# A change to a kernel

A Trainium2 kernel in Tile. Each change is traced through the code before it is run; then its result is given, and at the end why.

## The inputs

From the reference program:

~~~python
D_MODEL = 1024
BATCH = 1
SEQ = 1024
DEPTH = 1
DEC_BATCH = 1
DEC_SEQ = 32
PAST_LEN = 256
CHUNK = 64
GLA_HEADS = 4
GLA_DK = 64
GLA_DV = 128
GLA_LR = 16
GLA_GATE_TAU = 16.0
GDN_HEADS = 4
GDN_DK = 128
GDN_DV = 128
CONV_W = 4
GLA_QK = GLA_HEADS * GLA_DK
GLA_V = GLA_HEADS * GLA_DV
GDN_QK = GDN_HEADS * GDN_DK
GDN_V = GDN_HEADS * GDN_DV
GDN_QKV = 2 * GDN_QK + GDN_V
D_MIX = GLA_V + GDN_V
IN_SIZES = (GLA_QK, GLA_QK, GLA_V, GLA_LR, GLA_V, GDN_QKV, GDN_HEADS, GDN_HEADS, GDN_V)
N_IN = GLA_QK * 2 + GLA_V * 2 + GLA_LR + GDN_QKV + 2 * GDN_HEADS + GDN_V
PEER_HEADS = 8
PEER_QDIM = 256
PEER_HALF = PEER_QDIM // 2
N_KEYS = 128
N_EXPERTS = N_KEYS * N_KEYS
PEER_TOPK = 16
PEER_BLOCK = 256
NORM_EPS = 1e-6
kernel_name = "hymba_gla_gdn_peer_stream_step"
_drawn_inputs = setup_inputs
def setup_inputs(seed: int = 0) -> dict:
    key = jax.random.key(seed)
    ks = jax.random.split(key, 24)
    f32 = jnp.float32
    nrm = lambda k, shape, scale: jax.random.normal(k, shape, f32) * scale
    dt = jnp.exp(jax.random.uniform(ks[12], (DEPTH, GDN_HEADS), f32, math.log(1e-3), math.log(1e-1)))
    return {
        "x_prompt": nrm(ks[0], (BATCH, SEQ, D_MODEL), 1.0),
        "x_sample": nrm(ks[1], (DEC_BATCH, DEC_SEQ, D_MODEL), 1.0),
        "state_gla": nrm(ks[2], (DEPTH, DEC_BATCH, GLA_HEADS, GLA_DK, GLA_DV), 0.1),
        "state_gdn": nrm(ks[3], (DEPTH, DEC_BATCH, GDN_HEADS, GDN_DK, GDN_DV), 0.1),
        "state_gdn_conv": nrm(ks[4], (DEPTH, DEC_BATCH, CONV_W - 1, GDN_QKV), 1.0),
        "norm_mix_w": 1.0 + nrm(ks[5], (DEPTH, D_MODEL), 0.02),
        "w_in": nrm(ks[6], (DEPTH, D_MODEL, N_IN), D_MODEL ** -0.5),
        "gla_w_gk2": nrm(ks[7], (DEPTH, GLA_LR, GLA_QK), GLA_LR ** -0.5),
        "gla_b_gk": nrm(ks[8], (DEPTH, GLA_QK), 0.1),
        "gla_norm_w": 1.0 + nrm(ks[9], (DEPTH, GLA_DV), 0.02),
        "gdn_conv_w": nrm(ks[10], (DEPTH, CONV_W, GDN_QKV), CONV_W ** -0.5),
        "gdn_a_log": jnp.log(jax.random.uniform(ks[11], (DEPTH, GDN_HEADS), f32, 1.0, 16.0)),
        "gdn_dt_bias": jnp.log(jnp.expm1(dt)),
        "gdn_norm_w": 1.0 + nrm(ks[13], (DEPTH, GDN_DV), 0.02),
        "w_out": nrm(ks[14], (DEPTH, D_MIX, D_MODEL), D_MIX ** -0.5),
        "norm_ffn_w": 1.0 + nrm(ks[15], (DEPTH, D_MODEL), 0.02),
        "peer_wq": nrm(ks[16], (DEPTH, D_MODEL, PEER_HEADS * PEER_QDIM), D_MODEL ** -0.5),
        "peer_k1": nrm(ks[17], (DEPTH, PEER_HEADS, N_KEYS, PEER_HALF), PEER_HALF ** -0.5),
        "peer_k2": nrm(ks[18], (DEPTH, PEER_HEADS, N_KEYS, PEER_HALF), PEER_HALF ** -0.5),
        "peer_u": nrm(ks[19], (DEPTH, N_EXPERTS, D_MODEL), D_MODEL ** -0.5),
        "peer_v": nrm(ks[20], (DEPTH, N_EXPERTS, D_MODEL), D_MODEL ** -0.5),
        "norm_final_w": 1.0 + nrm(ks[21], (D_MODEL,), 0.02),
    }
def setup_inputs(seed=0):
    import zlib
    import numpy as np
    out = dict(_drawn_inputs(seed))
    spreads = {}
    factors = {'gla_norm_w': 6.87,
     'gdn_norm_w': 7.304,
     'norm_ffn_w': 8.0,
     'peer_wq': 4.343,
     'peer_k1': 4.385,
     'peer_k2': 4.439,
     'peer_u': 4.698,
     'peer_v': 4.214,
     'norm_final_w': 2.745}
    for name, (base, spread) in spreads.items():
        noise = np.random.default_rng([zlib.crc32(name.encode()), seed]).standard_normal(out[name].shape)
        drawn = base * np.exp(spread * noise) if base else spread * noise
        out[name] = __import__('jax').numpy.asarray(drawn.astype(out[name].dtype))
    for name, factor in factors.items():
        out[name] = (out[name] * factor).astype(out[name].dtype)
    return out
~~~

## The kernel

This version passes the check below. Parts that the changes do not touch are left out, as marked.

~~~python
from contextlib import ExitStack, nullcontext
from itertools import chain
import numpy as np
import concourse.bass as bass
import concourse.tile as tile
from concourse import mybir
from concourse._compat import with_exitstack
from concourse.masks import make_identity
F32 = mybir.dt.float32
F32R = mybir.dt.float32r
I32 = mybir.dt.int32
U8 = mybir.dt.uint8
U16 = mybir.dt.uint16
BF16 = mybir.dt.bfloat16
AF = mybir.ActivationFunctionType
ALU = mybir.AluOpType
AX = mybir.AxisListType
P = 128
D = 1024
KB = D // P
SEQ = 1024
DEC = 32
NT = SEQ // P
EPS = 1e-6
NEG = -3.0e38
TOPK = 16
NCAND = 50
LENS = [16, 8, 5, 4, 3, 2, 2, 2]
OFFS = [0, 16, 24, 29, 33, 36, 38, 40, 42, 43, 44, 45, 46, 47, 48, 49]
PROJ = [[0, 1, "S"], [2, 3, 4], [5, 6, 7]]
GROUPS = [[0], [1, "S"], [2, 3], [4, 5], [6, 7]]
DENSE = [3, 4, 5, 6, "S"]
HALVES = [9, 8]
CB = 4
OB = 2
SB = {"s_w2k_128": 9, "s_w1k_256": 4, "s_w1k_64": 6, "s_qh": 2}
COMING = {1: [0, 1], 2: [2, 3]}
CP = 2
BGN = [0, 0, 14, 14, 14, 14, 14, 14, 14]
GORD = [3, "S", 4, 5, 6]
GN = 3
WB = 2
UB = 3
VB = 5
NG = NT + 1 - len(DENSE)
WDB = 3
EARLY = [0, 1, 2]
SP0 = 2
W2 = 10
TM = 4
GT = 32
def bc(ap, shape):
    return ap.to_broadcast(shape)
@with_exitstack
def layer_kernel(ctx: ExitStack, tc: tile.TileContext, A: dict):
    nc = tc.nc
    mm = nc.tensor.matmul
    const = ctx.enter_context(tc.tile_pool(name="const", bufs=1))
    dram = ctx.enter_context(tc.tile_pool(name="dram", bufs=1, space=bass.MemoryType.DRAM))
    psum = ctx.enter_context(tc.tile_pool(name="psum", bufs=1, space=bass.MemoryType.PSUM))
    gs = ctx.enter_context(tc.tile_pool(name="gs", bufs=1, side="right"))
    rctx = ExitStack()
    rt = rctx.enter_context(tc.tile_pool(name="rt", bufs=1))
    mctx = ExitStack()
    mc = mctx.enter_context(tc.tile_pool(name="mc", bufs=1))
    mx = mctx.enter_context(tc.tile_pool(name="mx", bufs=1))
    nbank = [0]
    def bank(name, stream=None):
        if stream is None:
            nbank[0] += 1
            stream = ("rt", "gla", "rt", "gla", "gdA", "gdB")[nbank[0] % 6]
        return psum.tile([P, 512], F32, name=name, tag=stream, bufs=1 if stream in ("gdA", "gdB") else 2)
    def mixer_tables():
        tc.keep_in_program_order(nc.scalar.preload_act_table_set("natural_log_exp_and_others"))
    mixer_tables()
    ident = const.tile([P, P], F32, name="ident")
    make_identity(nc, ident)
    ones = const.tile([P, P], F32, name="ones")
    nc.gpsimd.memset(ones, 1.0)
    eps = const.tile([P, 1], F32, name="eps")
    nc.vector.memset(eps, EPS)
    tri = mc.tile([P, P], F32, name="tri")
    nc.gpsimd.memset(tri, 1.0)
    nc.gpsimd.affine_select(out=tri, in_=tri, pattern=[[1, P]], base=0, channel_multiplier=-1,
                            compare_op=ALU.is_ge, fill=0.0)
    stc = mc.tile([P, P], F32, name="stc")
    nc.gpsimd.memset(stc, 1.0)
    nc.gpsimd.affine_select(out=stc, in_=stc, pattern=[[-1, P]], base=-1, channel_multiplier=1,
                            compare_op=ALU.is_ge, fill=0.0)
    iota128 = const.tile([P, P], F32, name="iota128")
    nc.gpsimd.iota(iota128, pattern=[[1, P]], base=0, channel_multiplier=0,
                   allow_small_or_imprecise_dtypes=True)
    offs = const.tile([P, 15], F32, name="offs")
    for q in range(15):
        nc.gpsimd.memset(offs[:, q:q + 1], float(OFFS[q + 1]))
    noffs = const.tile([P, 15], F32, name="noffs")
    nc.vector.tensor_scalar(noffs, offs, -1.0, 1.0, op0=ALU.mult, op1=ALU.add)
    def row_bcast(name, src, n, pool):
        t = pool.tile([P, n], F32, name=name)
        nc.sync.dma_start(t, bass.AP(tensor=src.tensor, offset=src.offset, ap=[[0, P], [1, n]]))
        return t
    def ntok(t):
        return DEC if t == "S" else P
    xres, h2d, xdram = {}, {}, {}
    MD = sum(ntok(t) for t in DENSE)
    dcol = {t: i * P for i, t in enumerate(DENSE)}
    h2Td = dram.tile([P, KB, MD], F32, name="h2Td")
    where, d_sm, d_qk, d_cv, d_tm = {}, [], [], [], []
    for g, ts in enumerate(PROJ):
        for i, t in enumerate(ts):
            where[t] = g, i
        n = i * P + ntok(t)
        d_sm.append(dram.tile([64, n], F32, name=f"d_sm{g}"))
        d_qk.append(dram.tile([P, 4, n], F32, name=f"d_qk{g}"))
        d_cv.append(dram.tile([P, 12, n], F32, name=f"d_cv{g}"))
        d_tm.append(dram.tile([3, n, 512], F32, name=f"d_tm{g}"))
    gd = dram.tile([P, P // CB, MD // GT, CB * GT], F32, name="gd")
    def rms_scale(x, n, pool):
        ss = pool.tile([P, 1], F32, name="rs_ss", bufs=3)
        if pool.name == "rt":
            junk = rt.tile([P, D], BF16, name="rs_junk", tag="T")
        elif pool.name == "dv":
            junk = dn.tile([P, D], BF16, name="rs_junk", tag="w", bufs=3)
        else:
            junk = gp.tile([P, D], F32, name="rs_junk", tag="vg", bufs=VB)
        nc.scalar.activation(junk[:n], x, AF.Square, accum_out=ss[:n])
        return inverse_rms(ss, n, pool)
    def inverse_rms(ss, n, pool):
        r = pool.tile([P, 1], F32, name="rs_r", bufs=3)
        nc.scalar.activation(r[:n], ss[:n], AF.Ln, bias=eps[:n], scale=1.0 / D)
        nc.scalar.activation(r[:n], r[:n], AF.Exp, scale=-0.5)
        return r
    def transpose_rows(dst, off, src, n, halves=(0, 1), stream=None):
        for half in halves:
            p = bank("ptr", stream)
            for j in range(4):
                b = (half * 4 + j if len(halves) == 2 else j) * P
                nc.tensor.transpose(p[:, j * P:j * P + n], src[:n, b:b + P],
                                    ident[:n, :n])
            nc.scalar.copy(dst[:, half * 4:half * 4 + 4, off:off + n],
                           p.rearrange("p (j t) -> p j t", j=4)[:, :, :n])
    def col(t):
        return SEQ if t == "S" else t * P
    def split(hi, lo, x):
        nc.scalar.copy(hi, x)
        nc.vector.tensor_tensor(lo, x, hi.bitcast(F32), op=ALU.subtract)
        return hi, lo
    def mm3(out, a, b, first, last, **kw):
        mm(out, a[0], b[0], start=first, stop=False, **kw)
        mm(out, a[1], b[0], start=False, stop=False, **kw)
        mm(out, a[0], b[1], start=False, stop=last, **kw)
    aA, egA, nrA = [], [], []
    for g, ts in enumerate(PROJ):
        aA.append(mc.tile([P, len(ts), 4], F32, name=f"aA{g}"))
        egA.append(mc.tile([P, len(ts), 12], F32, name=f"egA{g}"))
        nrA.append(mc.tile([P, len(ts), 20], F32, name=f"nrA{g}"))
    def pieces(g):
        ts = PROJ[g]
        nf = sum(t != "S" for t in ts)
        return [(0, nf, P)] + [(nf, nf + 1, DEC)] * (nf < len(ts))
    def frame_gates(g, p1, smT, dtb, nexa):
        ni = len(PROJ[g])
        a, eg = aA[g], egA[g]
        sm = p1.tile([P, ni, 8], F32, name="sm")
# ... lines 165 to 167 left out
        for i0, i1, n in pieces(g):
# ... lines 169 to 173 left out
        x = p1.tile(S3, F32, name="gx")
        nc.vector.tensor_tensor(x, sm[:, :, 0:4], bc(dtb[:, None, :], S3), op=ALU.add)
        e = p1.tile(S3, F32, name="ge")
        nc.vector.scalar_tensor_tensor(e, x, -1.0, x, op0=ALU.mult, op1=ALU.min)
        nc.scalar.activation(e, e, AF.Exp)
        ib = p1.tile(S3, F32, name="ib")
# ... lines 180 to 193 left out
    def frame_norms(g, p1, ss, ib):
        ni = len(PROJ[g])
        nr = nrA[g]
        for i0, i1, n in pieces(g):
            nc.vector.tensor_scalar(ss[:n, i0:i1], ss[:n, i0:i1], EPS, None, op0=ALU.add)
        ln = p1.tile([P, ni, 8], F32, name="lnn")
# ... lines 200 to 208 left out
    def project(g):
        tiles = PROJ[g]
        ni = len(tiles)
        N = (ni - 1) * P + ntok(tiles[-1])
        first, last = g == 0, g == len(PROJ) - 1
        sample = tiles[-1] == "S"
        streams = ("pv", "pv", "gla", "gla", "rt", "gdA", "gdB") if first else ("pv",)
        turn = [0]
        def pbank(name):
            turn[0] += 1
            return bank(name, streams[turn[0] % len(streams)])
        xin = []
        for t in tiles:
            x = rt.tile([P, D], F32, name="x", tag="xr", bufs=2)
            nc.sync.dma_start(x[:ntok(t)], A["xs"] if t == "S" else A["xp"][t * P:(t + 1) * P, :])
            xin.append(x)
            if t == tiles[0]:
                nmix = rt.tile([P, D], F32, name="nmix", tag="wqb", bufs=4)
                nc.sync.dma_start(nmix, bass.AP(tensor=A["nmix"].tensor, offset=A["nmix"].offset, ap=[[0, P], [1, D]]))
        hh = p1.tile([P, KB, 3 * P], F32R, name="hh")
        hl = p1.tile([P, KB, 3 * P], F32R, name="hl")
        def chunk(src):
            w = rt.tile(list(src.shape), F32, name="w", tag="wqb", bufs=4)
            nc.sync.dma_start(w, src)
            wh = p1.tile(list(src.shape), F32R, name="wh", tag="wh", bufs=WB)
            wl = p1.tile(list(src.shape), F32R, name="wl", tag="wl", bufs=WB)
            return split(wh, wl, w)
        for i, t in enumerate(tiles):
            n, x = ntok(t), xin[i]
            ss = p1.tile([P, 1], F32, name="ss", bufs=2)
            junk = rt.tile([P, D], BF16, name="rs_junk", tag="T")
# ... lines 240 to 252 left out
        def by_channel(src):
            p = pbank("pcm")
            for kh in range(2):
                w = chunk(src[kh])
                for a, b in ((w[0], hh), (w[0], hl), (w[1], hh)):
                    for k in range(4):
                        mm(p[:, :N], a[:, k], b[:, kh * 4 + k, :N], start=b is hh and a is w[0] and kh + k == 0,
                           stop=a is w[1] and kh * 4 + k == KB - 1)
            return p
        def row_tile():
            return p1.tile([P, 3 * P], F32, name="row", bufs=2)
        if first:
            cw = pk["cw"] = p1.tile([P, 12, 4], F32, name="cw")
            nc.sync.dma_start(cw, A["convw"])
            pk["gw"] = p1.tile([P, 2, P], F32, name="gw")
# ... lines 268 to 270 left out
            pk["hist"] = p1.tile([P, 12, 3], F32, name="hist")
            nc.vector.memset(pk["hist"], 0.0)
            pk["tails"] = p1.tile([P, 12, 3], F32, name="tails")
# ... lines 274 to 285 left out
        ss = p1.tile([P, ni, 8], F32, name="ssn")
# ... lines 287 to 289 left out
        def norms():
            b, sq = sqs.pop(0)
            pn = bank("pn", "rt")
            for i, t in enumerate(tiles):
                n, o = ntok(t), i * P + (3 if t == "S" else 0)
                mm(pn[:n, i:i + 1], sq[:, o:o + n], ones[:, 0:1], start=True, stop=True)
            for i0, i1, n in pieces(g):
                nc.scalar.copy(ss[:n, i0:i1, b], pn[:n, i0:i1])
            if b == 7:
                frame_norms(g, p1, ss, ib)
        for u in range(16):
# ... lines 301 to 311 left out
            L = N + 3 if sample else N
            ci = p1.tile([P, 3 * P + 3], F32, name="ci", bufs=1)
# ... lines 314 to 327 left out
            if b < 8:
                sq = p1.tile([P, 3 * P], F32, name="sq", bufs=1)
# ... lines 330 to 335 left out
        for u in range(6):
# ... lines 337 to 351 left out
            for i, t in enumerate(tiles):
                n = ntok(t)
                o = p1.tile([P, 256], F32, name="o", bufs=OB)
# ... lines 355 to 369 left out
    def inputs(t):
        n = ntok(t)
        g, c0 = where[t][0], where[t][1] * P
        sml = mtile(t, [64, n], "sml", bufs=2)
        nc.sync.dma_start(sml, d_sm[g][:, c0:c0 + n])
        nc.vector.memset(sml[32:33], 1.0)
        qk = mtile(t, [P, 4, n], "qk", bufs=2)
        nc.sync.dma_start(qk, d_qk[g][:, :, c0:c0 + n])
        cv = mtile(t, [P, 12, n], "cv", bufs=2)
        nc.sync.dma_start(cv, d_cv[g][:, :, c0:c0 + n])
        mixT[t] = rt.tile([P, KB, n], F32, name="mixT", tag="mixS" if t == "S" else "mixT", bufs=1 if t == "S" else 3)
        return gdn_free(t, cv), gla(t, qk, sml[:33])
    def by_token(t, c):
        n = ntok(t)
        g, c0 = where[t][0], where[t][1] * P
        x = mx.tile([P, 512], F32, name=f"tm{c}", tag="tm", bufs=TM)
        nc.sync.dma_start(x[:n], d_tm[g][c, c0:c0 + n, :])
        return x
    def mtile(t, shape, name, tag=None, bufs=1):
        if t != "S":
            return mx.tile(shape, F32, name=name, tag=tag or name, bufs=bufs)
        tag = "s_" + (f"{tag}_{int(np.prod(shape[1:]))}" if tag in ("w1k", "w2k") else name)
        return sp.tile(shape, F32, name=name, tag=tag, bufs=SB.get(tag, 1))
    def out_proj(tiles):
        for t in tiles:
            xres[t] = rt.tile([P, D], F32, name="xr", bufs=2)
            nc.sync.dma_start(xres[t][:ntok(t)], A["xs"] if t == "S" else A["xp"][t * P:(t + 1) * P, :])
        for half in range(8):
            w = rt.tile([P, KB, P], F32, name="wch", tag="wqb", bufs=4)
# ... lines 399 to 407 left out
        for t in tiles:
            n = ntok(t)
            xdram[t] = dram.tile([n, D], F32, name=f"xd_{t}")
            nc.sync.dma_start(xdram[t], xres[t][:n])
    def route(tiles):
        offs = {}
        N = 0
# ... lines 415 to 417 left out
        h2T = rt.tile([P, KB, N], F32, name="h2T", bufs=1)
        nffn = rt.tile([P, D], F32, name="nffn", tag="wqb", bufs=4)
        nc.sync.dma_start(nffn, bass.AP(tensor=A["nffn"].tensor, offset=A["nffn"].offset, ap=[[0, P], [1, D]]))
        for t in tiles:
# ... lines 422 to 428 left out
            else:
                h2d[t] = dram.tile([n, D], F32, name=f"h2d_{t}")
                nc.sync.dma_start(h2d[t], h2[:n])
        vt = {t: rt.tile([P, 16, 16], F32, name="vt", bufs=2) for t in tiles}
        it = {t: rt.tile([P, 16, 16], U16, name="it", bufs=2) for t in tiles}
        for b in range(16):
            w = rt.tile([P, KB + 1, P], F32, name="wqb", tag="wqb", bufs=4)
# ... lines 436 to 439 left out
            qb = rt.tile([P, N], F32, name="qb", bufs=2)
# ... lines 441 to 445 left out
            for i, t in enumerate(tiles):
                n = ntok(t)
                sc = rt.tile([P, P], F32, name="sc", bufs=2)
                nc.scalar.copy(sc[:n], ps[:n, i * P:(i + 1) * P])
                sc2 = rt.tile([P, P], F32, name="sc2", bufs=2)
# ... lines 451 to 461 left out
    def routing(tiles):
        yield from out_proj(tiles)
        yield from route(tiles)
    def gla(t, qk, glrT):
# ... lines 466 to 468 left out
        if t == "S":
            S = mtile(t, [P, 2, P], "s1_S", tag="w1k", bufs=8)
            nc.sync.dma_start(S, A["sgla"].rearrange("(c two) d e -> (two d) c e", two=2))
        else:
            S = S1["P"]
# ... lines 474 to 485 left out
        G = mtile(t, [P, 2, n], "G", tag="w1k", bufs=8)
# ... lines 487 to 502 left out
        for lv in range(-1, n.bit_length() - 1):
            if lv < 0:
                qh, kh = qk[:, 0:2], qk[:, 2:4]
            else:
                s = 1 << lv
                E = mtile(t, [P, 2, n], "E", tag="w1k", bufs=8)
# ... lines 509 to 542 left out
        mix = head_norm(n, oh, None, g1, sp.tile([P, 512], F32, name="s_mix") if t == "S" else None)
        yield None
        pS = bank("pgs", st)
# ... lines 546 to 555 left out
    def head_norm(n, o, rq, gate, mix=None):
        which = "A" if rq is None else "B"
        if mix is None:
            mix = mx.tile([P, 512], F32, name="mix")
        ss = mx.tile([P, 4], F32, name="hn_ss" + which, bufs=1)
        junk = mx.tile([P, P], F32, name="hn_junk" + which)
# ... lines 562 to 574 left out
    def gdn_free(t, cv):
# ... lines 576 to 593 left out
        LT = mtile(t, [P, 4, n], "LT", tag="w2k", bufs=W2)
# ... lines 595 to 601 left out
        QK = mtile(t, [P, 4, n], "QK", tag="w2k", bufs=W2)
        nc.vector.tensor_tensor(QK[:n], pq[:n, :4 * n].rearrange("p (h t) -> p h t", h=4), dec[:n], op=ALU.mult)
        def v3(p):
            return p[:n, :4 * n].rearrange("p (h t) -> p h t", h=4)
        X = mtile(t, [P, 4, n], "X", tag="w2k", bufs=W2)
        XT = mtile(t, [P, 4, n], "XT", tag="w2k", bufs=W2)
        idb = bc(ident[:n, None, :n], [n, 4, n])
        nlv = n.bit_length() - 1
        for lv in range(nlv):
            if lv == 0:
                ML = mtile(t, [P, 4, n], "ML", tag="w2k", bufs=W2)
# ... lines 613 to 625 left out
            nc.vector.tensor_tensor(T1[:n], v3(p1), bc(lmt[:n, lv, None, :n], [n, 4, n]), op=ALU.mult)
            def blk(x, half):
                return x.rearrange("p (b x) -> p b x", x=2 * s)[:, :, half * s:(half + 1) * s]
            def upd(x, p, half):
                xv = x[:n].rearrange("p h (b x) -> p (h b) x", x=2 * s)[:, :, half * s:(half + 1) * s]
                nc.vector.tensor_tensor(xv, xv, p[:n, :2 * n].rearrange("p (c x) -> p c x", x=s), op=ALU.subtract)
# ... lines 632 to 645 left out
    def gdn_state(t):
        n = ntok(t)
        if t == "S":
            S = mx.tile([P, 4, P], F32, name="s2_S", tag="w2k", bufs=W2)
            nc.sync.dma_start(S, A["sgdn"].rearrange("h d e -> d h e"))
        else:
            S = S2["P"]
# ... lines 653 to 659 left out
        kt = mx.tile(H4, F32, name="kt", tag="w2k", bufs=W2)
# ... lines 661 to 665 left out
        vy = mx.tile(H4, F32, name="vy", tag="w2k", bufs=W2)
# ... lines 667 to 677 left out
        py = bank("py", "gdB")
        for h in range(4):
            mm(py[:n, h * P:(h + 1) * P], XT[:n, h, :], ry[:n, h, :], start=True, stop=True)
        z = mx.tile(H4, F32, name="z", tag="w2k", bufs=W2)
        nc.vector.tensor_tensor(z[:n], py[:n].rearrange("p (h d) -> p h d", h=4), bc(nbr2[:n, :, None], [n, 4, P]),
                                op=ALU.mult)
        zd = mx.tile(H4, F32, name="zd", tag="w2k", bufs=W2)
# ... lines 685 to 689 left out
        o = mx.tile([P, 512], F32, name="od", tag="w2k", bufs=W2)
# ... lines 691 to 711 left out
    def select(t, vt, it, h0=0, h1=8):
        n, H = ntok(t), h1 - h0
        hs = slice(h0, h1)
        v4 = vt.rearrange("p (h two) k -> p h two k", two=2)[:n, hs]
        i4 = it.rearrange("p (h two) k -> p h two k", two=2)[:n, hs]
        ca = rt.tile([P, 8, NCAND], F32, name="ca")
# ... lines 718 to 722 left out
        scv = rt.tile([P, 8, 16], F32, name="scv")
        pos = rt.tile([P, 8, 16], U16, name="pos")
        yield None
        for h in range(H):
            ca2 = rt.tile([P, NCAND], F32, name="ca2", bufs=2)
# ... lines 728 to 735 left out
        posf = rt.tile([P, 8, 16], F32, name="posf")[:n, :H]
        nc.vector.tensor_copy(posf, pos[:n, :H])
        S3 = [n, H, 16]
        M = rt.tile([P, 15, P], U8, name="M")[:n, :, :H * 16]
# ... lines 740 to 743 left out
        if h0 == 0:
            pool = rt if t in DENSE else gs
            picked[t] = [rt.tile([P, P], U16, name="i1", bufs=len(DENSE)), rt.tile([P, P], U16, name="i2", bufs=len(DENSE)),
                         pool.tile([P, P], F32, name="gate", bufs=len(DENSE) if t in DENSE else NG)]
        i1, i2, g3 = [x.rearrange("p (h k) -> p h k", h=8)[:n, hs] for x in picked[t][:3]]
        nc.scalar.copy(i1, bc(i4[:, :, 0, 0:1], S3))
        base = rt.tile([P, 8, 16], F32, name="base")[:n, :H]
# ... lines 751 to 758 left out
        q2 = rt.tile([P, 8, 16], U16, name="q2")[:n, :H]
        nc.vector.scalar_tensor_tensor(q2, posf, float(OFFS[8]), base, op0=ALU.is_lt, op1=ALU.mult)
        T = rt.tile([P, 8, 16, 8], U16, name="T")[:n, :H]
        nc.scalar.copy(T, bc(i4[:, :, 1, None, 0:8], [n, H, 16, 8]))
        for w in (8, 4, 2, 1):
            bit = rt.tile([P, 8, 16], U16, name="bit", bufs=2)[:n, :H]
            nc.vector.tensor_scalar(bit, q2, w, None, op0=ALU.bitwise_and)
            nc.vector.copy_predicated(T[:, :, :, 0:w], bc(bit[:, :, :, None], [n, H, 16, w]),
                                      bc(i4[:, :, 1, None, 8:16], [n, H, 16, 8]) if w == 8 else T[:, :, :, w:2 * w])
        nc.scalar.copy(i2, T[:, :, :, 0])
        if t not in DENSE:
            row_numbers(t, hs)
        yield None
        nc.vector.tensor_tensor(g3, sc, bc(sc[:, :, 0:1], S3), op=ALU.subtract)
        nc.scalar.activation(g3, g3, AF.Exp)
        gsum = rt.tile([P, 8], F32, name="gsum")[:n, :H]
        nc.vector.tensor_reduce(out=gsum, in_=g3, axis=AX.X, op=ALU.add)
        nc.vector.reciprocal(gsum, gsum)
        nc.vector.tensor_tensor(g3, g3, bc(gsum[:, :, None], S3), op=ALU.mult)
        yield None
        if h1 == 8:
            sel[t] = picked[t] if t in DENSE else prepare_rows(t)
    def selecting(wait=False):
        while chosen or (wait and running[0]):
            if chosen:
                yield from select(*chosen.pop(0))
            else:
                yield None
    def mark_end():
        running[0] = False
        yield None
    def gate_matrix(t):
        i1, i2, gate = sel[t]
        n = ntok(t)
        ff = gx.tile([P, 2, P], F32, name="ff")
        nc.scalar.copy(ff[:n, 0, :], i1[:n])
        nc.scalar.copy(ff[:n, 1, :], i2[:n])
        p = bank("pgt", "gla")
        for i, x in enumerate((ff[:n, 0, :], ff[:n, 1, :], gate[:n])):
            nc.tensor.transpose(p[:, i * n:(i + 1) * n], x, ident[:n, :n])
        fw = gx.tile([P, 3, P], F32, name="gmf")
        nc.scalar.copy(fw[:, :, :n], p[:, :3 * n].rearrange("p (a t) -> p a t", a=3))
        f1, f2, gT = [fw[:, i, :] for i in range(3)]
        for ch in range(n // GT):
            st = gx.tile([P, P, GT], F32, name="gst", bufs=2)
            for q in range(GT // 4):
                t0 = ch * GT + q * 4
                Aq = gx.tile([P, 4, P], F32, name="gA", tag="gab", bufs=6)
                Bq = gx.tile([P, 4, P], F32, name="gB", tag="gab", bufs=6)
                nc.vector.tensor_tensor(Bq, bc(iota128[:, None, :], [P, 4, P]), bc(f2[:, t0:t0 + 4, None], [P, 4, P]),
                                        op=ALU.is_equal)
                nc.vector.tensor_tensor(Aq, bc(iota128[:, None, :], [P, 4, P]), bc(f1[:, t0:t0 + 4, None], [P, 4, P]),
                                        op=ALU.is_equal)
                for j in range(4):
                    nc.scalar.activation(Aq[:, j, :], Aq[:, j, :], AF.Copy, scale=gT[:, t0 + j:t0 + j + 1])
                pm = bank("pgm", ("gla", "gdA", "gla", "gdB")[q % 4])
                for j in range(4):
                    mm(pm[:, j * P:(j + 1) * P], Aq[:, j, :], Bq[:, j, :], start=True, stop=True)
                nc.scalar.copy(st[:, :, q * 4:q * 4 + 4].rearrange("p i t -> p t i"),
                               pm.rearrange("p (t i) -> p t i", t=4))
                yield None
            nc.sync.dma_start(gd[:, :, dcol[t] // GT + ch, :], st.rearrange("p (g c) t -> p g (c t)", c=CB))
    def dense_in():
        M = MD
        hl = dn.tile([P, KB, M], F32R, name="hl")
        hh = dn.tile([P, KB, M], F32R, name="hh")
        hp = []
        for kb in range(KB):
            hx = dn.tile([P, M], F32, name="hx", tag="w", bufs=3)
            nc.sync.dma_start(hx, h2Td[:, kb, :])
            hp.append(split(hh[:, kb, :], hl[:, kb, :], hx))
        return hp
    def dense(hp):
        M = MD
        MF = M - DEC
        DQ = D // 4
        whole = DENSE[:-1]
        pS = bank("pS", "gdB")
        vrows = A["v"].rearrange("(a b) d -> b a d", b=P)
        for j in range(P // CB):
            G = dv.tile([P, M // GT, CB, GT], F32, name="G", bufs=2)
            if j > 0:
                nc.sync.dma_start(G, gd[:, j].rearrange("p c (b f) -> p c b f", b=CB))
            ws, vs = [], []
            for b in range(CB):
                blk = j * CB + b
                ux = dv.tile([P, KB, P], F32, name="ux", tag="vx", bufs=4)
                (nc.scalar if blk < 1 else nc.sync).dma_start(ux, A["ut"][blk])
                uh = dv.tile([P, KB, P], F32R, name="uh", bufs=2)
                ul = dv.tile([P, KB, P], F32R, name="ul", bufs=2)
                with tc.high_priority() if blk < 1 else nullcontext():
                    u = split(uh, ul, ux)
                w = dn.tile([P, M], F32, name="w", bufs=3)
                f = 0
                for nf in HALVES:
                    cs = slice(f * GT, (f + nf) * GT)
                    f += nf
                    pD = bank("pD", "rt")
                    for kb in range(KB):
                        mm3(pD[:, :nf * GT], (u[0][:, kb, :], u[1][:, kb, :]), [x[:, cs] for x in hp[kb]],
                            kb == 0, kb == KB - 1)
                    nc.scalar.activation(w[:, cs], pD[:, :nf * GT], AF.Gelu_apprx_tanh)
                if blk == P - 1:
                    mixer_tables()
                if j == 0 and b == 0:
                    nc.sync.dma_start(G, gd[:, j].rearrange("p c (b f) -> p c b f", b=CB))
                w3 = w.rearrange("p (c f) -> p c f", f=GT)
                nc.vector.tensor_tensor(w3, w3, G[:, :, b, :], op=ALU.mult)
                wh = dv.tile([P, MF], F32R, name="wh", bufs=CB)
                wl = dv.tile([P, MF], F32R, name="wl", bufs=CB)
                ws.append(split(wh, wl, w[:, :MF]))
                vx = dv.tile([P, D], F32, name="vx", tag="vx", bufs=4)
                nc.sync.dma_start(vx, vrows[blk])
                vh = dv.tile([P, D], F32R, name="vh", bufs=CB)
                vl = dv.tile([P, D], F32R, name="vl", bufs=CB)
                vs.append(split(vh, vl, vx))
                for c in range(4):
                    mm(pS[c * DEC:(c + 1) * DEC, :DQ], w[:, MF:], vx[:, c * DQ:(c + 1) * DQ], start=blk == 0,
                       stop=blk == P - 1, tile_position=(0, c * DEC), skip_group_check=True)
            if j == 0:
                acc = [dv.tile([P, D], F32, name=f"acc{t}") for t in whole]
                accS = dv.tile([P, DQ], F32, name="accS")
                for t, a in zip(whole, acc):
                    nc.sync.dma_start(a, xdram[t])
                for c in range(4):
                    nc.sync.dma_start(accS[c * DEC:(c + 1) * DEC, :], xdram["S"][:, c * DQ:(c + 1) * DQ])
            for ti in range(len(whole)):
                for half in range(2):
                    p = bank("pV", ("gla", ("gla", "gdA")[ti % 2])[half])
                    cs = slice(half * 512, (half + 1) * 512)
                    ts_ = slice(ti * P, (ti + 1) * P)
                    for b in range(CB):
                        mm3(p, [x[:, ts_] for x in ws[b]], [x[:, cs] for x in vs[b]], b == 0, b == CB - 1)
                    nc.vector.tensor_tensor(acc[ti][:, cs], acc[ti][:, cs], p, op=ALU.add)
        nf = dv.tile([P, D], F32, name="nfD", tag="vx", bufs=4)
        load_nfin(nf)
        def whole_norm(ti):
            final_norm(acc[ti], dv, nf)
            nc.sync.dma_start(A["yp"][whole[ti] * P:(whole[ti] + 1) * P, :], acc[ti])
        def short_norm():
            sq = dn.tile([P, 2, P], F32, name="sq", tag="w", bufs=3)
            nc.vector.tensor_tensor(accS, accS, pS[:, :DQ], op=ALU.add)
            ss = dv.tile([P, 1], F32, name="rs_ss", bufs=3)
            nc.scalar.activation(sq.rearrange("p a b -> p (a b)"), accS, AF.Square, accum_out=ss)
            part = sq[:, 0, :DEC]
            nc.vector.tensor_reduce(out=part, in_=ident.rearrange("p (c t) -> p t c", c=4), axis=AX.X, op=ALU.add)
            fold = sq[:, 1, :]
            nc.vector.tensor_copy(fold.rearrange("p (c t) -> p c t", c=4), bc(part[:, None, :], [P, 4, DEC]))
            pn = bank("pn", "gdA")
            mm(pn[:, 0:1], fold, ss, start=True, stop=True)
            r = inverse_rms(pn[:, 0:1], P, dv)
            nfS = dn.tile([P, DQ], F32, name="nfS", tag="w", bufs=3)
            for c in range(4):
                nc.sync.dma_start(nfS[c * DEC:(c + 1) * DEC], bass.AP(
                    tensor=A["nfin"].tensor, offset=A["nfin"].offset + c * DQ, ap=[[0, DEC], [1, DQ]]))
            nc.vector.scalar_tensor_tensor(accS, accS, r, nfS, op0=ALU.mult, op1=ALU.mult)
            for c in range(4):
                nc.sync.dma_start(A["ys"][:, c * DQ:(c + 1) * DQ], accS[c * DEC:(c + 1) * DEC, :])
        whole_norm(0)
        short_norm()
        for ti in range(1, len(whole)):
            whole_norm(ti)
    def load_nfin(dst):
        nc.sync.dma_start(dst, bass.AP(tensor=A["nfin"].tensor, offset=A["nfin"].offset, ap=[[0, P], [1, D]]))
    def final_norm(x, pool, nf):
        r = rms_scale(x, P, pool)
        nc.vector.scalar_tensor_tensor(x, x, r, nf, op0=ALU.mult, op1=ALU.mult)
    def idx_of(ap):
        return bass.IndirectOffsetOnAxis(ap=ap, axis=0)
    def row_numbers(t, hs):
        if hs.start == 0:
            picked[t] += [rt.tile([P, P], F32, name="ef"), gs.tile([P, P], I32, name="ei", bufs=NG)]
        i1, i2, _, ef, ei = [x[:, hs.start * 16:hs.stop * 16] for x in picked[t]]
        nc.vector.scalar_tensor_tensor(ef, i1, 128.0, i2, op0=ALU.mult, op1=ALU.add)
        nc.vector.tensor_copy(ei, ef)
    def prepare_rows(t):
        _, _, gate, ef, ei = picked[t]
        eiT = gs.tile([P, P], I32, name="eiT", bufs=NG)
        pe = bank("pe", "rt")
        nc.tensor.transpose(pe[:, :P], ef, ident)
        nc.vector.tensor_copy(eiT, pe[:, :P])
        return ei, eiT, gate
    def u_phase(t, ei, eiT, gate):
        act = gs.tile([P, P], F32, name="act", bufs=2)
        h2 = ge.tile([P, D], F32, name="h2", bufs=1)
        nc.sync.dma_start(h2, h2d[t])
        yield None
        for k in range(P):
            e = t == 0 or k % 4 < 3
            g = (ge if e else gp).tile([P, D], F32, name="ug", bufs=UB if e else 1)
            nc.gpsimd.indirect_dma_start(out=g, out_offset=None, in_=A["u"], in_offset=idx_of(ei[:, k:k + 1]))
            nc.vector.scalar_tensor_tensor(g, g, 1.0, h2, op0=ALU.mult, op1=ALU.mult,
                                           accum_out=act[:, k:k + 1])
            yield None
        with tc.high_priority():
            nc.scalar.activation(act, act, AF.Gelu_apprx_tanh)
            if t in EARLY:
                mixer_tables()
            nc.vector.tensor_tensor(act, act, gate, op=ALU.mult)
            wT = gs.tile([P, P], F32, name="wT", bufs=2)
            pw = bank("pw", "pv")
            nc.tensor.transpose(pw[:, :P], act, ident)
            nc.scalar.copy(wT, pw[:, :P])
        ready[t] = eiT, wT
    def v_phase(t, more):
        eiT, wT = ready[t]
        pv = [bank("pv0", "pv"), bank("pv1", "pv")]
        W4 = wT.rearrange("p (c r) -> p c r", c=4)
        for r in range(32):
            wd = gp.tile([P, 4, 32], F32, name="wd", bufs=WDB)
            nc.vector.scalar_tensor_tensor(wd, bc(iota128[:, None, :32], [P, 4, 32]), float(r),
                                           bc(W4[:, :, r:r + 1], [P, 4, 32]), op0=ALU.is_equal, op1=ALU.mult)
            vs = []
            for c in range(4):
                tok = c * 32 + r
                if more and (r % 2 or c % 2):
                    g = ge.tile([P, D], F32, name="ug", bufs=UB) if c < 3 else gp.tile([P, D], F32, name="ug", bufs=1)
                else:
                    g = gp.tile([P, D], F32, name="vg", bufs=VB)
                nc.gpsimd.indirect_dma_start(out=g, out_offset=None, in_=A["v"],
                                             in_offset=idx_of(eiT[:, tok:tok + 1]))
                vs.append(g)
                yield None
            def product(half, c):
                return mm(pv[half][c * 32:(c + 1) * 32, :], wd[:, c, :], vs[c][:, half * 512:(half + 1) * 512],
                          start=(r == 0), stop=(r == 31), tile_position=(0, c * 32), skip_group_check=True)
            with tc.issue_after(product(0, 3).ins):
                for half in range(2):
                    for c in range(3 + half):
                        product(half, c)
        x = gp.tile([P, D], F32, name="xf", tag="vg", bufs=VB)
        nc.sync.dma_start(x, xdram[t])
        for half in range(2):
            cs = slice(half * 512, (half + 1) * 512)
            nc.vector.tensor_tensor(x[:, cs], x[:, cs], pv[half], op=ALU.add)
        nf = gp.tile([P, D], F32, name="nf", tag="vg", bufs=VB)
        load_nfin(nf)
        final_norm(x, gp, nf)
        nc.sync.dma_start(A["yp"][t * P:(t + 1) * P, :], x)
    def urgent(gen):
        while True:
            with tc.high_priority():
                if next(gen, 0) == 0:
                    return
            yield None
    def some(gen, n, pace=1):
        while n is None or n > 0:
            for _ in range(pace):
                if next(gen, 0) == 0:
                    return
            n = n and n - 1
            yield None
    def values(t, more):
        return urgent(v_phase(t, more))
    def weave(*gens):
        gens = [g for g in gens if g is not None]
        while gens:
            for g in list(gens):
                if next(g, 0) == 0:
                    gens.remove(g)
    ready = {}
    p1ctx = ExitStack()
    p1 = p1ctx.enter_context(tc.tile_pool(name="p1", bufs=1))
    spctx = ExitStack()
    sp = spctx.enter_context(tc.tile_pool(name="sp", bufs=1, side="right"))
    weave(project(0))
    lmt = mc.tile([P, 7, P], BF16, name="lmt")
    lm0 = mc.tile([P, P], F32, name="lm0")
    lmw = mc.tile([P, P], F32, name="lmw", tag="eps2")
    lmu = mc.tile([P, 8, P], U8, name="lmu")
    nc.gpsimd.memset(lmt, 1.0)
    for i in range(7):
        s = 1 << i
        nb = P // (2 * s)
        lm = lm0 if i == 0 else lmw
        nc.gpsimd.memset(lm, 1.0)
        for dst, pats in ((lm, (([[-2 * s, nb], [0, 2], [0, s]], 0, 1),
                                ([[2 * s, nb], [0, 2], [0, s]], s - 1, -1),
# ... lines 1037 to 1041 left out
            for pat, base, cm in pats:
                nc.gpsimd.affine_select(out=v, in_=v, pattern=pat, base=base, channel_multiplier=cm,
                                        compare_op=ALU.is_ge, fill=0.0)
        nc.vector.tensor_copy(lmu[:, i, :], lm)
    nc.vector.tensor_copy(lmu[:, 7, :], ident)
    gk2 = mc.tile([33, 256], F32, name="gk2")
    nc.vector.memset(gk2, 0.0)
# ... lines 1049 to 1051 left out
    S1["P"] = mc.tile([P, 2, P], F32, name="s1_P")
    S2["P"] = mc.tile([P, 4, P], F32, name="s2_P")
    nc.gpsimd.memset(S1["P"], 0.0)
    nc.gpsimd.memset(S2["P"], 0.0)
    sel, picked, mixT = {}, {}, {}
    gdn_pending = {}
    behind, chosen = iter(()), []
# ... lines 1059 to 1062 left out
    for k in range(NT + 1):
        parts = [selecting(), some(behind, BGN[k])]
        if k in coming:
            last = coming[k] is not coming.get(k + 1)
            parts.append(some(coming[k], None if last else 13, 1 if not last else CP))
        if k:
            parts.append(gdn_state(k - 1) if k != 2 else chain(gdn_state(1), gdn_state("S")))
        if k == 0:
            free_s, gla_s = inputs("S")
# ... lines 1072 to 1076 left out
        if k == 2:
            spctx.close()
            ge = ctx.enter_context(tc.tile_pool(name="ge", bufs=1, side="right", reuse_waits="tile"))
        if k in coming and last and k + 1 not in coming:
            p1ctx.close()
            gp = ctx.enter_context(tc.tile_pool(name="gp", bufs=1, side="right", reuse_waits="tile"))
# ... lines 1083 to 1093 left out
    gx = rctx.enter_context(tc.tile_pool(name="gx", bufs=1, reuse_waits="tile"))
    dn = ctx.enter_context(tc.tile_pool(name="dn", bufs=1, side="right", reuse_waits="tile"))
# ... lines 1096 to 1099 left out
    hp = dense_in()
    rctx.close()
    dv = ctx.enter_context(tc.tile_pool(name="dv", bufs=1, reuse_waits="tile"))
# ... lines 1103 to 1108 left out
OUTS = dict(yp=(SEQ, D), ys=(DEC, D), o_gla_p=(4, 64, 128), o_gdn_p=(4, 128, 128), o_conv_p=(128, 12, 3),
# ... lines 1110 to 1116 left out
    def rows(m):
        return m.reshape(KB, P, m.shape[1]).transpose(1, 0, 2)
# ... lines 1119 to 1121 left out
    def parts(m, k):
        return rows(m).reshape(P, KB // k, k, m.shape[1]).transpose(1, 0, 2, 3)
# ... lines 1124 to 1142 left out
def kernel(**inputs):
# ... lines 1144 to 1146 left out
    arrays, A = {}, {}
    for name, a in prepare(**inputs).items():
        a = np.ascontiguousarray(a)
        arrays[name] = a
        A[name] = nc.dram_tensor(name, a.shape, mybir.dt.from_np(a.dtype), kind="ExternalInput").ap()
    for name, shape in OUTS.items():
        A[name] = nc.dram_tensor(name, shape, F32, kind="ExternalOutput").ap()
# ... lines 1154 to 1156 left out
    def conv(a):
        return np.ascontiguousarray(a.transpose(2, 1, 0)).reshape(1, 1, 3, 1536)
# ... lines 1159 to 1161 left out
~~~

## The check

Each version is built for the chip and then run in the instruction-level simulator with its race detector on. The run must end, and the outputs must be finite and agree with the reference within bounds. A version can fail by a data race, a semaphore race, a deadlock, NaN or inf, wrong values, a read of memory that it has not written, or a refusal by the build. The simulator fills memory that was never written with NaN and refuses most reads of bytes that still belong to an earlier tile. Tile gives a tile its slot at its first write; tiles of one tag take their slots in the order in which the code first writes them, while other ready work may be reordered; a deadlock over slots is found when the kernel is built.

## Change 1, to the kernel above

~~~diff
--- before.py
+++ after.py
@@ -29,22 +29,21 @@
 OFFS = [0, 16, 24, 29, 33, 36, 38, 40, 42, 43, 44, 45, 46, 47, 48, 49]
 PROJ = [[0, 1, "S"], [2, 3, 4], [5, 6, 7]]
 GROUPS = [[0], [1, "S"], [2, 3], [4, 5], [6, 7]]
-DENSE = [3, 4, 5, 6, "S"]
-HALVES = [9, 8]
+DENSE = [3, 4, 5, 6]
 CB = 4
 OB = 2
 SB = {"s_w2k_128": 9, "s_w1k_256": 4, "s_w1k_64": 6, "s_qh": 2}
 COMING = {1: [0, 1], 2: [2, 3]}
 CP = 2
 BGN = [0, 0, 14, 14, 14, 14, 14, 14, 14]
-GORD = [3, "S", 4, 5, 6]
-GN = 3
+GORD = [3, 4, 5, 6]
+GN = 2
 WB = 2
 UB = 3
 VB = 5
 NG = NT + 1 - len(DENSE)
 WDB = 3
-EARLY = [0, 1, 2]
+EARLY = [0, 1, "S", 2]
 SP0 = 2
 W2 = 10
 TM = 4
@@ -830,10 +829,6 @@
         return hp
     def dense(hp):
         M = MD
-        MF = M - DEC
-        DQ = D // 4
-        whole = DENSE[:-1]
-        pS = bank("pS", "gdB")
         vrows = A["v"].rearrange("(a b) d -> b a d", b=P)
         for j in range(P // CB):
             G = dv.tile([P, M // GT, CB, GT], F32, name="G", bufs=2)
@@ -849,42 +844,31 @@
                 with tc.high_priority() if blk < 1 else nullcontext():
                     u = split(uh, ul, ux)
                 w = dn.tile([P, M], F32, name="w", bufs=3)
-                f = 0
-                for nf in HALVES:
-                    cs = slice(f * GT, (f + nf) * GT)
-                    f += nf
-                    pD = bank("pD", "rt")
-                    for kb in range(KB):
-                        mm3(pD[:, :nf * GT], (u[0][:, kb, :], u[1][:, kb, :]), [x[:, cs] for x in hp[kb]],
-                            kb == 0, kb == KB - 1)
-                    nc.scalar.activation(w[:, cs], pD[:, :nf * GT], AF.Gelu_apprx_tanh)
+                pD = bank("pD", "rt")
+                for kb in range(KB):
+                    mm3(pD, (u[0][:, kb, :], u[1][:, kb, :]), hp[kb], kb == 0, kb == KB - 1)
+                nc.scalar.activation(w, pD, AF.Gelu_apprx_tanh)
                 if blk == P - 1:
                     mixer_tables()
                 if j == 0 and b == 0:
                     nc.sync.dma_start(G, gd[:, j].rearrange("p c (b f) -> p c b f", b=CB))
                 w3 = w.rearrange("p (c f) -> p c f", f=GT)
                 nc.vector.tensor_tensor(w3, w3, G[:, :, b, :], op=ALU.mult)
-                wh = dv.tile([P, MF], F32R, name="wh", bufs=CB)
-                wl = dv.tile([P, MF], F32R, name="wl", bufs=CB)
-                ws.append(split(wh, wl, w[:, :MF]))
+                wh = dv.tile([P, M], F32R, name="wh", bufs=CB)
+                wl = dv.tile([P, M], F32R, name="wl", bufs=CB)
+                ws.append(split(wh, wl, w))
                 vx = dv.tile([P, D], F32, name="vx", tag="vx", bufs=4)
                 nc.sync.dma_start(vx, vrows[blk])
                 vh = dv.tile([P, D], F32R, name="vh", bufs=CB)
                 vl = dv.tile([P, D], F32R, name="vl", bufs=CB)
                 vs.append(split(vh, vl, vx))
-                for c in range(4):
-                    mm(pS[c * DEC:(c + 1) * DEC, :DQ], w[:, MF:], vx[:, c * DQ:(c + 1) * DQ], start=blk == 0,
-                       stop=blk == P - 1, tile_position=(0, c * DEC), skip_group_check=True)
             if j == 0:
-                acc = [dv.tile([P, D], F32, name=f"acc{t}") for t in whole]
-                accS = dv.tile([P, DQ], F32, name="accS")
-                for t, a in zip(whole, acc):
+                acc = [dv.tile([P, D], F32, name=f"acc{t}") for t in DENSE]
+                for t, a in zip(DENSE, acc):
                     nc.sync.dma_start(a, xdram[t])
-                for c in range(4):
-                    nc.sync.dma_start(accS[c * DEC:(c + 1) * DEC, :], xdram["S"][:, c * DQ:(c + 1) * DQ])
-            for ti in range(len(whole)):
+            for ti in range(len(DENSE)):
                 for half in range(2):
-                    p = bank("pV", ("gla", ("gla", "gdA")[ti % 2])[half])
+                    p = bank("pV", ("gla", ("gdA", "gdB")[ti % 2])[half])
                     cs = slice(half * 512, (half + 1) * 512)
                     ts_ = slice(ti * P, (ti + 1) * P)
                     for b in range(CB):
@@ -892,32 +876,9 @@
                     nc.vector.tensor_tensor(acc[ti][:, cs], acc[ti][:, cs], p, op=ALU.add)
         nf = dv.tile([P, D], F32, name="nfD", tag="vx", bufs=4)
         load_nfin(nf)
-        def whole_norm(ti):
-            final_norm(acc[ti], dv, nf)
-            nc.sync.dma_start(A["yp"][whole[ti] * P:(whole[ti] + 1) * P, :], acc[ti])
-        def short_norm():
-            sq = dn.tile([P, 2, P], F32, name="sq", tag="w", bufs=3)
-            nc.vector.tensor_tensor(accS, accS, pS[:, :DQ], op=ALU.add)
-            ss = dv.tile([P, 1], F32, name="rs_ss", bufs=3)
-            nc.scalar.activation(sq.rearrange("p a b -> p (a b)"), accS, AF.Square, accum_out=ss)
-            part = sq[:, 0, :DEC]
-            nc.vector.tensor_reduce(out=part, in_=ident.rearrange("p (c t) -> p t c", c=4), axis=AX.X, op=ALU.add)
-            fold = sq[:, 1, :]
-            nc.vector.tensor_copy(fold.rearrange("p (c t) -> p c t", c=4), bc(part[:, None, :], [P, 4, DEC]))
-            pn = bank("pn", "gdA")
-            mm(pn[:, 0:1], fold, ss, start=True, stop=True)
-            r = inverse_rms(pn[:, 0:1], P, dv)
-            nfS = dn.tile([P, DQ], F32, name="nfS", tag="w", bufs=3)
-            for c in range(4):
-                nc.sync.dma_start(nfS[c * DEC:(c + 1) * DEC], bass.AP(
-                    tensor=A["nfin"].tensor, offset=A["nfin"].offset + c * DQ, ap=[[0, DEC], [1, DQ]]))
-            nc.vector.scalar_tensor_tensor(accS, accS, r, nfS, op0=ALU.mult, op1=ALU.mult)
-            for c in range(4):
-                nc.sync.dma_start(A["ys"][:, c * DQ:(c + 1) * DQ], accS[c * DEC:(c + 1) * DEC, :])
-        whole_norm(0)
-        short_norm()
-        for ti in range(1, len(whole)):
-            whole_norm(ti)
+        for t, a in zip(DENSE, acc):
+            final_norm(a, dv, nf)
+            nc.sync.dma_start(A["yp"][t * P:(t + 1) * P, :], a)
     def load_nfin(dst):
         nc.sync.dma_start(dst, bass.AP(tensor=A["nfin"].tensor, offset=A["nfin"].offset, ap=[[0, P], [1, D]]))
     def final_norm(x, pool, nf):
@@ -933,17 +894,30 @@
         nc.vector.tensor_copy(ei, ef)
     def prepare_rows(t):
         _, _, gate, ef, ei = picked[t]
+        n = ntok(t)
         eiT = gs.tile([P, P], I32, name="eiT", bufs=NG)
         pe = bank("pe", "rt")
-        nc.tensor.transpose(pe[:, :P], ef, ident)
-        nc.vector.tensor_copy(eiT, pe[:, :P])
+        nc.tensor.transpose(pe[:, :n], ef[:n], ident[:n, :n])
+        nc.vector.tensor_copy(eiT[:, :n], pe[:, :n])
+        if t == "S":
+            ei, gate = spread(ei, "eiS", I32), spread(gate, "gateS", F32)
         return ei, eiT, gate
+    def spread(x, name, dtype):
+        y = gs.tile([P, DEC], dtype, name=name)
+        for c in range(4):
+            nc.sync.dma_start(y[c * DEC:(c + 1) * DEC], x[:DEC, c * DEC:(c + 1) * DEC])
+        return y
     def u_phase(t, ei, eiT, gate):
         act = gs.tile([P, P], F32, name="act", bufs=2)
         h2 = ge.tile([P, D], F32, name="h2", bufs=1)
-        nc.sync.dma_start(h2, h2d[t])
-        yield None
-        for k in range(P):
+        slots = DEC if t == "S" else P
+        if t == "S":
+            for c in range(4):
+                nc.sync.dma_start(h2[c * DEC:(c + 1) * DEC], h2d[t])
+        else:
+            nc.sync.dma_start(h2, h2d[t])
+        yield None
+        for k in range(slots):
             e = t == 0 or k % 4 < 3
             g = (ge if e else gp).tile([P, D], F32, name="ug", bufs=UB if e else 1)
             nc.gpsimd.indirect_dma_start(out=g, out_offset=None, in_=A["u"], in_offset=idx_of(ei[:, k:k + 1]))
@@ -951,26 +925,32 @@
                                            accum_out=act[:, k:k + 1])
             yield None
         with tc.high_priority():
-            nc.scalar.activation(act, act, AF.Gelu_apprx_tanh)
+            nc.scalar.activation(act[:, :slots], act[:, :slots], AF.Gelu_apprx_tanh)
             if t in EARLY:
                 mixer_tables()
-            nc.vector.tensor_tensor(act, act, gate, op=ALU.mult)
+            nc.vector.tensor_tensor(act[:, :slots], act[:, :slots], gate[:, :slots], op=ALU.mult)
             wT = gs.tile([P, P], F32, name="wT", bufs=2)
             pw = bank("pw", "pv")
-            nc.tensor.transpose(pw[:, :P], act, ident)
-            nc.scalar.copy(wT, pw[:, :P])
+            if t == "S":
+                for c in range(4):
+                    cs = slice(c * DEC, (c + 1) * DEC)
+                    mm(pw[cs, :DEC], act[:, :DEC], ident[:, cs], start=True, stop=True, tile_position=(0, c * DEC))
+            else:
+                nc.tensor.transpose(pw[:, :P], act, ident)
+            nc.scalar.copy(wT[:, :ntok(t)], pw[:, :ntok(t)])
         ready[t] = eiT, wT
     def v_phase(t, more):
         eiT, wT = ready[t]
         pv = [bank("pv0", "pv"), bank("pv1", "pv")]
-        W4 = wT.rearrange("p (c r) -> p c r", c=4)
-        for r in range(32):
+        ns = ntok(t) // 4
+        W4 = wT[:, :ntok(t)].rearrange("p (c r) -> p c r", c=4)
+        for r in range(ns):
             wd = gp.tile([P, 4, 32], F32, name="wd", bufs=WDB)
             nc.vector.scalar_tensor_tensor(wd, bc(iota128[:, None, :32], [P, 4, 32]), float(r),
                                            bc(W4[:, :, r:r + 1], [P, 4, 32]), op0=ALU.is_equal, op1=ALU.mult)
             vs = []
             for c in range(4):
-                tok = c * 32 + r
+                tok = c * ns + r
                 if more and (r % 2 or c % 2):
                     g = ge.tile([P, D], F32, name="ug", bufs=UB) if c < 3 else gp.tile([P, D], F32, name="ug", bufs=1)
                 else:
@@ -981,20 +961,29 @@
                 yield None
             def product(half, c):
                 return mm(pv[half][c * 32:(c + 1) * 32, :], wd[:, c, :], vs[c][:, half * 512:(half + 1) * 512],
-                          start=(r == 0), stop=(r == 31), tile_position=(0, c * 32), skip_group_check=True)
+                          start=(r == 0), stop=(r == ns - 1), tile_position=(0, c * 32), skip_group_check=True)
             with tc.issue_after(product(0, 3).ins):
                 for half in range(2):
                     for c in range(3 + half):
                         product(half, c)
         x = gp.tile([P, D], F32, name="xf", tag="vg", bufs=VB)
-        nc.sync.dma_start(x, xdram[t])
+        if t == "S":
+            nc.gpsimd.memset(x, 0.0)
+            for c in range(4):
+                nc.sync.dma_start(x[c * 32:c * 32 + ns], xdram[t][c * ns:(c + 1) * ns])
+        else:
+            nc.sync.dma_start(x, xdram[t])
         for half in range(2):
             cs = slice(half * 512, (half + 1) * 512)
             nc.vector.tensor_tensor(x[:, cs], x[:, cs], pv[half], op=ALU.add)
         nf = gp.tile([P, D], F32, name="nf", tag="vg", bufs=VB)
         load_nfin(nf)
         final_norm(x, gp, nf)
-        nc.sync.dma_start(A["yp"][t * P:(t + 1) * P, :], x)
+        if t == "S":
+            for c in range(4):
+                nc.sync.dma_start(A["ys"][c * ns:(c + 1) * ns], x[c * 32:c * 32 + ns])
+        else:
+            nc.sync.dma_start(A["yp"][t * P:(t + 1) * P, :], x)
     def urgent(gen):
         while True:
             with tc.high_priority():
~~~

### Trace

1. The diff, hunk by hunk.
- Constants: "S" leaves `DENSE` and `GORD` and joins `EARLY`; `HALVES` goes; `GN` 3→2. So `MD` 544→512 and `NG = NT + 1 - len(DENSE)` 4→5.
- `dense` head: `MF`, `DQ`, `whole` and the bank `pS` (tag gdB) go.
- `dense` body: one `pD` per block over all 512 columns; `wh`, `wl` become [P, M]; `accS` goes; `pV` also uses tag gdB.
- `dense` tail: `short_norm` goes; four `final_norm` calls remain.
- `prepare_rows`: transpose limited to `[:n]`; new `spread` with tiles `eiS`, `gateS` in `gs`.
- `u_phase`: `slots` = 32 for "S"; `h2` loaded four times; four matmuls into `pw` replace the transpose.
- `v_phase`: `ns = ntok(t) // 4`; memset of `x`; split load and split store to `A["ys"]`.
- Not in the diff but newly reached for "S": `row_numbers`, through `if t not in DENSE:` in `select`.

2. Dense path. M = 512, so `pD` is a whole bank of 512 fp32, and `hp[kb]` holds [P, 512] views: each matmul output fits one bank. `gd` has `MD // GT` = 16 chunks; `dcol` = {3: 0, 4: 128, 5: 256, 6: 384}; `dcol[t] // GT + ch` runs 0..3 for tile 3 and 12..15 for tile 6, which matches `G` of [P, 16, 4, 32]. For `pV`: ti=0 takes gla then gdA, ti=1 gla then gdB, ti=3 gla then gdB. Is gdB free, with `bufs=1`? Its long holder `pS` is removed, and each `pV` is released by the add into `acc[ti]` that follows it. The removed block read `w` and `vx` directly and added only waits on those tiles; `split` is still their reader. This path is consistent.

3. Who writes `i1` and `i2` for "S"? They are allocated in `select` as `rt.tile([P, P], U16, name="i1", bufs=len(DENSE))` and likewise `i2`. The views are cut to the token count:
`i1, i2, g3 = [x.rearrange("p (h k) -> p h k", h=8)[:n, hs] for x in picked[t][:3]]`.
With `n = ntok("S")` = 32, the writes `nc.scalar.copy(i1, bc(i4[:, :, 0, 0:1], S3))` and `nc.scalar.copy(i2, T[:, :, :, 0])` cover partitions 0..31. The last of these is the printed write of `i2`, directly before the call. Lines 751 to 758 are left out; the names `i1`, `i2` in that scope are the 32-partition views.

4. Who reads them? Before the change "S" was in `DENSE`, and its only reader was `gate_matrix`, with `i1[:n]` and `i2[:n]`. Now `if t not in DENSE: row_numbers(t, hs)` fires for "S". There:
`i1, i2, _, ef, ei = [x[:, hs.start * 16:hs.stop * 16] for x in picked[t]]`
`nc.vector.scalar_tensor_tensor(ef, i1, 128.0, i2, op0=ALU.mult, op1=ALU.add)`
The slice is `x[:, ...]` on the full tiles in `picked[t]`, all 128 partitions. Does anything limit it to 32? `row_numbers` has no `ntok` and the diff leaves it unchanged. In the passing version it ran only for tiles 0, 1, 2 and 7, each with n = 128, where every partition is written. For "S" it reads partitions 32..127 of `i1` and `i2`.

5. What do those partitions hold? `bufs=len(DENSE)` is now 4 slots per tag. By `GROUPS = [[0], [1, "S"], ...]` the "S" tile comes early, probably the third allocation; the driving lines are left out. If its slot is fresh, partitions 32..127 are never-written memory; if the slot or the address was used before, they belong to an earlier tile. In both cases this tile has not written the 96 × 128 × 2 = 24576 bytes per tile that the VectorE instruction reads. The check names a read of memory not written as a failure. This holds on every schedule, since no instruction writes those bytes under these names.

6. Would it show as NaN instead? The operands are U16, so any fill pattern converts to a finite number: at most 65535 × 128 + 65535 = 8454015, below 2^24. `tensor_copy(ei, ef)` carries it to `ei`. Downstream, `prepare_rows` reads only `ef[:32]` and `spread` only `x[:DEC, ...]`, so the garbage rows reach no gather index and no output. The fault is the read itself, not a value.

7. `spread` and `u_phase` for "S". `eiS[c*32 + tok, k] = ei[tok, c*32 + k]`: c=0 copies columns 0..31 to partitions 0..31, c=3 columns 96..127 to partitions 96..127. `gate[:32]` is written through `g3`. Both sides share a dtype, so the sync queue needs no cast. `h2d["S"]` is created in the `else:` branch of `route`, whose condition is left out; it is [32, D] by `h2[:n]`. The four loads fill all 128 partitions of `h2`. k runs 0..31, writing `act[:, 0..31]`; Gelu and the gate product read `[:, :slots]` only.

8. The four matmuls into `pw`. Output `pw[c*32 + k, tok]` = Σp `act[p, k]` · `ident[p, c*32 + tok]` = `act[c*32 + tok, k]`, the weight of expert slot c*32+k for token tok, the same layout as `eiT[:, :32]`. The column tile position c*32 equals the output's start partition. The Trainium skill, "PSUM — Partial Sum Buffer", states that a first matmul clears the written-bits only in the quadrants it writes and that different column tiles may share a bank. These calls lack `skip_group_check=True`, but each is a complete group with `start=True, stop=True`, so no accumulation group is open when the next begins. `wT[:, :32]` reads exactly the written columns.

9. `v_phase` for "S". ns = 8; r=0, c=0 gives tok 0; r=4, c=2 gives tok 20; r=7, c=3 gives tok 31, all inside `eiT[:, :32]`. `W4[:, c, r]` is `wT[:, c*8 + r]`. `wd` is nonzero only in column r, so `pv` row c*32+r gets token c*8+r and rows c*32+8..c*32+31 get zeros, written with `start=(r == 0)`. `x` is fully written by the GpSimd memset in SBUF, then rows c*32..c*32+7 are loaded; Tile orders the two writes. Zero rows give ln(1e-6), finite. The stores cover `ys` rows 0..31.

10. Slots and space. `gate`, `ei`, `eiT` get NG = 5 slots for the five gathered tiles 0, 1, "S", 2, 7. `gs` grows by 3 × 512 + 2 × 128 = 1792 bytes per partition; the total cannot be formed, as parts are left out. `act` and `wT` keep 2 slots and `h2` one; the order of the phases, and the use of `GN`, sit in left-out lines, so no cycle can be shown from the printed code.

11. Weighing. Certain on every schedule: the 128-partition read of `i1`, `i2` in `row_numbers` for a tile written on 32 partitions (steps 3 to 5), met in the selection of "S", before any new `u_phase` or `v_phase` code runs. Only possible, and unsupported by printed lines: a build refusal for space or a slot cycle (step 10). A pass would need the read of unwritten U16 bytes to go unremarked, as step 6 shows the values are harmless. The forecast is a refused read of unwritten or foreign bytes at the `scalar_tensor_tensor` in `row_numbers`.

Verdict before the run: it reads memory that it has not written, or goes out of bounds (chance of passing: 17 in 100).

### Result

The version read memory that it had not written, or went out of bounds.

~~~text
RuntimeError: Attempt to read data for sbuf tensor i1_10149 (id: 1505) accessed memory that's partially uninitialized
~~~

## Trying a fix

Steps 3 to 5 found this fault: the message's `i1_10149` is a tile named `i1`, partly uninitialized where `row_numbers` reads all 128 partitions for "S", written on 32. The repair must bound these views to `ntok(t)`, as the later readers already do.

~~~diff
--- before.py
+++ after.py
@@ -890,5 +890,5 @@
         if hs.start == 0:
             picked[t] += [rt.tile([P, P], F32, name="ef"), gs.tile([P, P], I32, name="ei", bufs=NG)]
-        i1, i2, _, ef, ei = [x[:, hs.start * 16:hs.stop * 16] for x in picked[t]]
+        i1, i2, _, ef, ei = [x[:ntok(t), hs.start * 16:hs.stop * 16] for x in picked[t]]
         nc.vector.scalar_tensor_tensor(ef, i1, 128.0, i2, op0=ALU.mult, op1=ALU.add)
         nc.vector.tensor_copy(ei, ef)
~~~

Both instructions in `row_numbers` now touch only partitions 0 to 31 for "S", which `select` writes. `prepare_rows` reads `ef[:n]` and `spread` reads `x[:DEC, ...]`, so nothing needs the missing rows; full tiles are unchanged. The patch adds no storage. The remaining risk is a fault the early stop hid, in the new gathered path of "S" or in left-out lines that order its phases. The printed layouts agree, so a pass is more likely. Chance of passing: 77 in 100.

The patched version passed the check.

The run confirms that bounding the views in `row_numbers` is enough for this check; the patched version was not run on a chip. The patch cures the fault, because the unwritten partitions are no longer read, and it gives up no overlap and no part of the change. Filling `i1` and `i2` before the copies in `select` would be another place, at the cost of extra writes. The new hunks for "S" passed together, and none was tested alone.

## Why change 1 failed

The rule comes from the check: every byte that a VectorE instruction such as this `scalar_tensor_tensor` reads must have been written under that tile, whether or not its value is used later.

Before the change "S" was in `DENSE`, so it never reached `row_numbers` and went to `gate_matrix`, which cuts its reads with `[:n]`. The tiles that did reach it were full.

By the code, only the checker objects: the surplus rows of `ef` and `ei` reach no gather index and no output (not run on a chip).

The trace in hindsight. Steps 3 to 5 decided it. Step 5 left open a fresh slot or an earlier tile's bytes; the message speaks of uninitialized memory, and "probably the third allocation" was a guess on left-out lines that stays unconfirmed. Step 3 could not see whether the left-out part of `select` adds a wider write; the message bears out for `i1` that none covers the whole tile. Steps 7 and 10 rested partly on left-out lines. The pass of the patched version shows no refusal for space and no slot cycle, and it agrees in the simulator with the layouts of steps 2, 7, 8 and 9, including the matmuls without `skip_group_check=True`.

To carry over. When a constant list moves a tile with fewer tokens onto another path, follow it into the functions the diff leaves unchanged, and compare each reader's partition slice (`x[:, ...]`) with the writer's (`[:n]`).
